# A change to a kernel

A Trainium2 kernel in raw Bass. Each change is traced through the code before it is run; then its result is given, and at the end why.

## The inputs

From the reference program:

~~~python
D_MODEL = 1024
BATCH = 1
SEQ = 256
DEPTH = 1
DEC_BATCH = 8
DEC_SEQ = 1
PAST_LEN = 2048
PAGE_SIZE = 128
EPS = 1e-6
GDN_HEADS = 8
GDN_DK = 128
GDN_DV = 128
CONV_W = 4
GDN_CHUNK = 64
MLA_HEADS = 8
Q_LORA = 512
KV_LORA = 512
NOPE_DIM = 128
ROPE_DIM = 64
V_DIM = 128
ROPE_THETA = 10000.0
Q_BLOCK = 128
MLA_SCALE = (NOPE_DIM + ROPE_DIM) ** -0.5
D_FF = 4 * D_MODEL
QKV_WIDTH = GDN_HEADS * (2 * GDN_DK + GDN_DV)
Z_WIDTH = GDN_HEADS * GDN_DV
LATENT_WIDTH = KV_LORA + ROPE_DIM
GATE_WIDTH = 2 * D_MODEL
OFF_Z = QKV_WIDTH
OFF_BETA = OFF_Z + Z_WIDTH
OFF_DECAY = OFF_BETA + GDN_HEADS
OFF_QDOWN = OFF_DECAY + GDN_HEADS
OFF_KVDOWN = OFF_QDOWN + Q_LORA
OFF_GATES = OFF_KVDOWN + LATENT_WIDTH
IN_WIDTH = OFF_GATES + GATE_WIDTH
IN_SPLITS = (OFF_Z, OFF_BETA, OFF_DECAY, OFF_QDOWN, OFF_KVDOWN, OFF_GATES)
kernel_name = 'hybrid_gdn_mla_gated_decoder_step'
~~~

The reference program's inputs, by name, type and shape:

~~~text
x_prompt: float32 [1, 256, 1024]
x_sample: float32 [8, 1, 1024]
cache_mla: float32 [1, 160, 128, 576]
state_gdn: float32 [1, 8, 8, 128, 128]
state_conv: float32 [1, 8, 3, 3072]
page_table: int32 [8, 16]
norm_mix: float32 [1, 1024]
w_in: float32 [1, 1024, 7248]
conv_w: float32 [1, 4, 3072]
a_log: float32 [1, 8]
dt_bias: float32 [1, 8]
gdn_norm: float32 [1, 128]
q_a_norm: float32 [1, 512]
w_uq: float32 [1, 512, 1536]
kv_a_norm: float32 [1, 512]
w_uk: float32 [1, 512, 1024]
w_uv: float32 [1, 512, 1024]
q_norm_nope: float32 [1, 128]
q_norm_rope: float32 [1, 64]
k_norm_nope: float32 [1, 128]
k_norm_rope: float32 [1, 64]
w_ya: float32 [1, 1024, 1024]
w_yb: float32 [1, 1024, 1024]
w_o: float32 [1, 1024, 1024]
norm_mlp: float32 [1, 1024]
w_up: float32 [1, 1024, 4096]
w_down: float32 [1, 4096, 1024]
~~~

## The kernel

This version passes the check below. Parts that the changes do not touch are left out, as marked.

~~~python
from contextlib import ExitStack
import numpy as np
import concourse.bass as bass
from concourse import mybir
F32 = mybir.dt.float32
F32R = mybir.dt.float32r
I32 = mybir.dt.int32
ALU = mybir.AluOpType
ACT = mybir.ActivationFunctionType
AX = mybir.AxisListType.X
RMAX = bass.bass_isa.ReduceOp.max
P = 128
D = 1024
TP = 256
NS = 8
T = TP + NS
KC = D // P
H = 8
EPS = 1e-6
SCALE = (128 + 64) ** -0.5
LAT = 512
ROPE = 64
LW = LAT + ROPE
PAST = 2048
PAGE = 128
PAGES = PAST // PAGE
NT = NS * PAGES
NG = NT // 4
OFF_BETA = 4096
OFF_QDOWN = OFF_BETA + 16
OFF_KV = OFF_QDOWN + 512
OFF_ROPE = OFF_KV + LAT
OFF_GATES = OFF_KV + LW
CONVW = 4
FF = 4 * D
CH = 128
LEVELS = 7
_at = 0
def _col(n):
    global _at
    a = _at
    _at += n
    return slice(a, _at)
C_ID, C_BD, C_ROT, C_ONE = _col(P), _col(P), _col(P), _col(P)
C_COS, C_SIN = _col(T), _col(T)
C_INCL, C_STRICT = _col(P), _col(P)
C_LVL = [_col(P) for _ in range(LEVELS)]
C_NEG = _col(3 * P)
C_ZW = _col(32)
C_ZP = _col(16)
C_RSC = _col(1)
C_RSG = _col(1)
C_ALL = _at
def constants():
# ... lines 55 to 63 left out
    c[:, C_COS] = np.tile(np.cos(ang).T, (4, 1))
    c[:, C_SIN] = np.tile(np.sin(ang).T, (4, 1))
# ... lines 66 to 79 left out
PR_CONV, PR_MIX, PR_QA, PR_KVA, PR_MLP, PR_GDN, PR_QN, PR_KN, PR_QR, PR_KR, PR_ALL = 0, 96, 104, 108, 112, 120, 121, 122, 123, 124, 125
SIDE = (["params", "x_sum", "kv_sum", "rope_raw", "decay_raw", "kr_sum", "qd_sum", "kr_rot", "nope_rows", "rope_rows"]
        + [f"nope{h}" for h in range(16)] + [f"rope{p}" for p in range(4)] + [f"rot{p}" for p in range(4)]
        + [f"row{k}" for k in range(6)])
SIDE_A = (["bg0", "bg1"] + [f"br{h}" for h in range(H)] + [f"gr{h}" for h in range(H)] + ["l2rows"] + [f"l2b{c}" for c in range(16)]
# ... lines 85 to 93 left out
SIDE_B = [f"rw{g}" for g in range(6)] + [f"cs{g}" for g in range(6)] + [f"vt{g}" for g in range(4)]
def a_count(name):
    return SIDE_A.index(name) + 1
def b_count(name):
    return SIDE_B.index(name) + 1
def side(name):
    return SIDE.index(name) + 1
FRONT_DONE = [("qeff_ready", 3), ("snew_ready", 1), ("yb_read", H), ("rows_out", 32)]
def build(nc, I, O):
    C_in, ctx = I["consts"], ExitStack()
    with ctx:
        sems = {}
        def S(name):
            if name not in sems:
                sems[name] = ctx.enter_context(nc.semaphore(name))
            return sems[name]
        taken = {}
        def place(name, shape, dt, off):
            off = (off + 31) // 32 * 32
            n = int(np.prod(shape[1:])) * 4
            taken[name] = (off, off + n)
            with ExitStack() as scope:
                if off:
                    scope.enter_context(nc.sbuf_tensor(f"below_{name}", [P, off // 4], F32))
                buffer = scope.enter_context(nc.sbuf_tensor(name, shape, dt))
            return buffer, off + n
# ... lines 120 to 127 left out
        qeff, o = place("qeff", [P, NS, 5, H], F32, o)
# ... lines 129 to 135 left out
        PERSIST = o
        ukh, o = place("ukh", [P, 4, D], F32R, o)
        ukl, o = place("ukl", [P, 4, D], F32R, o)
        ATT = o
# ... lines 140 to 146 left out
        QH = o
# ... lines 148 to 151 left out
        XN = o
# ... lines 153 to 199 left out
        LT = o
# ... lines 201 to 207 left out
        PROJ = o
# ... lines 209 to 227 left out
        x2n, _ = place("x2n", [P, KC, T], F32, taken["mT"][0])
        rel, o = place("rel", [P, 2, 4, T], F32, o)
        hsq, o = place("hsq", [P, 4, T], F32, o)
        ytok, o = place("ytok", [P, 3, D], F32, o)
        assert o <= 212800, o
        Hl, o = place("Hl", [P, 32, T], F32R, taken["yb"][0])
        assert o <= ATT
        o = ATT
        craw, o = place("craw", [P, 8, LW], F32, o)
        cTh, o = place("cTh", [P, 5, 512], F32R, o)
        cTl, o = place("cTl", [P, 5, 512], F32R, o)
        nath, o = place("nath", [P, 2, 4, 512], F32R, o)
        natl, o = place("natl", [P, 2, 4, 512], F32R, o)
        ksq, o = place("ksq", [P, 2, D], F32, o)
        qst, o = place("qst", [P, 5, P], F32R, o)
        pst, o = place("pst", [P, 2, 4, P], F32R, o)
        kss, o = place("kss", [P, 2, 4, H], F32, o)
        rk, o = place("rk", [P, 2, 4, H], F32, o)
        ssc, o = place("ssc", [P, 2, 4, H], F32, o)
        smax, o = place("smax", [P, 4, H], F32, o)
        pex, o = place("pex", [P, 2, 4, H], F32, o)
        mhalf, o = place("mhalf", [P, 4, H], F32, o)
        ssb, o = place("ssb", [48, 512], F32, o)
        sparts, o = place("sparts", [P, 4, 2, H], F32, o)
        pvs, o = place("pvs", [16, 512], F32, o)
        mall, o = place("mall", [P, NG, H], F32, o)
        lall, o = place("lall", [P, NG, H], F32, o)
        accT, o = place("accT", [P, NG, 4, H], F32, o)
        wall, o = place("wall", [P, NG, H], F32, o)
        mfin, o = place("mfin", [P, 3, NS, H], F32, o)
        lfin, o = place("lfin", [P, 2, NS, H], F32, o)
        gate, o = place("gate", [1, 1], F32, o)
# ... lines 260 to 264 left out
        ps = ctx.enter_context(nc.psum_tensor("ps", [P, 8, 512], F32))
# ... lines 266 to 281 left out
        NF = len(front)
        NP = NF
        NM = NP + 24
        QP = KC + 32
        QM = QP + 48
        wya, wyb, wo, wup, wdn = (I[n][0].rearrange("(c p) n -> p c n", p=P) for n in ("w_ya", "w_yb", "w_o", "w_up", "w_down"))
        UK = 4
        landed = []
        tot = [0] * 4
        for n, parts in enumerate(front):
            tot[n % 4] += 16 * len(parts)
            landed.append(tot[n % 4])
        landed_end = list(tot)
        def landed_later(ns, r):
            return landed_end[ns % 4] + 16 * ((ns - NF) // 4 + 1) + 16 * r
        def hi_of(n):
            return ukh[:, :, (n - UK) * 512:(n - UK + 1) * 512] if n in (UK, UK + 1) else wh[:, n % 2]
        def lo_of(n):
            return ukl[:, :, (n - UK) * 512:(n - UK + 1) * 512] if n in (UK, UK + 1) else wl[:, n % 2]
        trp = ps[:, 4:6, :].rearrange("p b n -> p (b n)")[:, 0:640].rearrange("p (c n) -> p c n", c=5)
        stp = ps[:, 6, 0:256].rearrange("p (t n) -> p t n", t=4)
        pvt = ps[:, 7, 0:64].rearrange("p (c n) -> p c n", c=4)
        def n_par(u):
            return u % 2
        def kps(u):
            return ps[:, 2 * (u % 2):2 * (u % 2) + 2, :]
        def b_bank(k):
            return ps[:, 4 + k % 4] if k < 12 else ps[:, k % 4]
        SPREAD = [SIDE_A[4 * k:min(4 * k + 4, SIDE_A.index("l2rows"))] for k in range(5)]
        def wait(eng, name, value):
            if not isinstance(value, int) or value > 0:
                eng.wait_ge(S(name), value)
        block = ctx.enter_context(nc.Block())
        @block.sync
        def _(sp):
# ... lines 317 to 338 left out
            def page(u, n):
                pg = sp.value_load(ptab[0:1, bass.ds(n, 1)] if not isinstance(n, int) else ptab[0:1, n:n + 1], min_val=0, max_val=I["cache_mla"].shape[1] - 1)
                sp.dma_start(craw[:, u, :], I["cache_mla"][0][bass.ds(pg, 1), :, :].rearrange("o p n -> p (o n)")).then_inc(S(f"page_landed{u}"), 16)
# ... lines 342 to 346 left out
            with sp.Fori(0, NT // 8 - 1) as i:
                for u in range(8):
# ... lines 349 to 351 left out
                    page(u, 8 * i + (u + 8))
            sp.wait_ge(S("k_done"), NT)
            sp.wait_ge(S("qk_done"), NG)
            sp.wait_ge(S("nat_hi"), NT)
            sp.wait_ge(S("nat_lo"), NT)
            sp.dma_start(scrow[:], I["state_conv"][0].rearrange("b w n -> (b w) n")).then_inc(S("scrow_landed"), 16)
            def load(ns, r, src):
                sp.wait_ge(S("w_hi"), ns - 3 + 4 * r)
                sp.wait_ge(S("w_lo"), ns - 3 + 4 * r)
                sp.dma_start(wraw[:, ns % 4], src).then_inc(S(f"w_landed{ns % 4}"), 16)
            def load_body(ns, r, w, col):
                for u in range(4):
                    load(ns + u, r, w[:, 4 * (u % 2):4 * (u % 2) + 4, bass.ds(col + 512 * (u // 2), 512)])
# ... lines 365 to 393 left out
        def _(g):
            nc.gpsimd.memset(wmisc[:], 0.0).then_inc(S("wmisc_clear"), 1)
            nc.gpsimd.memset(qeff[0:64, :, 4, :], 0.0).then_inc(S("qeff_clear"), 1)
            g.wait_ge(S("chunk_done"), 4 * NF)
            for c in range(4):
                i = nc.gpsimd.tensor_tensor(ukf[:, c, :], ukh[:, c, :].bitcast(F32), ukl[:, c, :].bitcast(F32), ALU.add)
            i.then_inc(S("ukf_ready"), 1)
            g.wait_ge(S("side_read"), len(SIDE))
            g.dma_start(O["rows_prompt"][0, 0].rearrange("(t p) n -> p t n", p=P), ltok[:, 0:2, :]).then_inc(S("rows_out"), 16)
            g.dma_start(O["rows_sample"][0, :, 0, :], ltok[0:NS, 2, :]).then_inc(S("rows_out"), 16)
            for w, val in FRONT_DONE:
                g.wait_ge(S(w), val)
            nc.gpsimd.memset(qst[:].bitcast(F32), 0.0).then_inc(S("att_clear"), 1)
            nc.gpsimd.memset(pst[:].bitcast(F32), 0.0).then_inc(S("att_clear"), 1)
            nc.gpsimd.memset(mhalf[:], -0.5).then_inc(S("att_clear"), 1)
            g.wait_ge(S("att_clear"), 3)
            def group(gg, y):
                g.wait_ge(S("ms_ready"), gg + 1)
                nc.gpsimd.tensor_tensor(rk[:, y], kss[:, y], mhalf[:], ALU.pow).then_inc(S("rk_ready"), 1)
                g.wait_ge(S("s_ready"), gg + 1)
                nc.gpsimd.tensor_tensor(gate[:], mhalf[0:1, 0, 0:1], mhalf[0:1, 0, 0:1], ALU.add)
                nc.gpsimd.partition_all_reduce(smax[:].rearrange("p t h -> p (t h)"), ssc[:, y].rearrange("p t h -> p (t h)"), P, RMAX).then_inc(S("smax_ready"), 1)
            with g.Fori(0, NG // 2) as i:
                for y in range(2):
                    group(2 * i + y, y)
            g.wait_ge(S("yb_ready"), 1)
            nc.gpsimd.memset(rw[:], 0.0).then_inc(S("rw_clear"), 1)
            def low_part(ns, r):
                g.wait_ge(S("w_hi"), ns + 1 + 4 * r)
                nc.gpsimd.tensor_tensor(wl[:, ns % 2], wraw[:, ns % 4], wh[:, ns % 2].bitcast(F32), ALU.subtract).then_inc(S("w_lo"), 1)
            g.wait_ge(S("w_lo"), NP + 12)
            for k in range(12):
# ... lines 426 to 429 left out
            nc.gpsimd.tensor_copy(T_[:], idb)
            nc.gpsimd.tensor_copy(U_[:], idb).then_inc(S("tu_ready"), 1)
            g.wait_ge(S("dt_exp"), 1)
            g.wait_ge(S("a_read"), a_count("br7"))
            nc.gpsimd.tensor_tensor(lT[:].rearrange("p (h n) i -> p h (n i)", n=2), dt_[:].rearrange("p (h n) i -> p h (n i)", n=2), br[:, :, 0:TP], ALU.mult).then_inc(S("lt_half"), 1)
            g.wait_ge(S("lt_half"), 1)
            nc.gpsimd.tensor_tensor(lT[:], lT[:], consts[:, C_STRICT].unsqueeze(1).to_broadcast([P, 16, CH]), ALU.mult).then_inc(S("lt_half"), 1)
            g.wait_ge(S("b_read"), b_count("vt3"))
            for u in range(16):
                i = nc.gpsimd.tensor_scalar(vt[:, u, :], vt[:, u, :], bg[:, u % 2, u // 2:u // 2 + 1], None, ALU.mult)
            i.then_inc(S("vb_ready"), 1)
            nc.gpsimd.tensor_copy(sm[:, 7].rearrange("p (s h) -> p s h", h=H), br[:, :, TP:T].rearrange("p h s -> p s h")).then_inc(S("beta_sample"), 1)
            g.wait_ge(S("a_read"), a_count("qk3"))
            g.wait_ge(S("eg_ready"), 1)
            nc.gpsimd.tensor_tensor(proj[:, 0:8, 0:TP], proj[:, 0:8, 0:TP], eg[:, :, 0:TP], ALU.mult).then_inc(S("qg_scaled"), 1)
            g.wait_ge(S("a_read"), a_count("urow"))
            for b in range(NS):
                if b >= 2:
                    g.wait_ge(S("a_done"), a_count(f"out{b - 2}_1"))
                nc.gpsimd.tensor_tensor(umask[b % 2][:], urow[:, 1, :].unsqueeze(1).to_broadcast([64, H, P]),
                                        consts[0:64, C_ID.start + 8 * b:C_ID.start + 8 * b + 8].unsqueeze(2).to_broadcast([64, H, P]), ALU.mult).then_inc(S("umask_ready"), 1)
            nc.gpsimd.tensor_copy(Bh[:], yb[:]).then_inc(S("yb_hi"), 1)
            g.wait_ge(S("yb_hi"), 1)
            nc.gpsimd.tensor_tensor(Bl[:], yb[:], Bh[:].bitcast(F32), ALU.subtract).then_inc(S("yb_split"), 1)
            for k in range(4):
                low_part(NM + k, 0)
        @block.scalar
        def _(act):
# ... lines 458 to 470 left out
            def hi(n):
                act.wait_ge(S(f"w_landed{n % 4}"), landed[n])
                before = {0: 0, 1: 0, UK: 1, UK + 1: 1, UK + 2: UK - 1, UK + 3: UK}.get(n, n - 1)
                if before:
                    act.wait_ge(S("chunk_done"), 4 * before)
                nc.scalar.activation(hi_of(n), wraw[:, n % 4], ACT.Copy).then_inc(S("w_hi"), 1)
            def square(out, src, sem):
                nc.scalar.activation(out, src, ACT.Square).then_inc(S(sem), 1)
            def sqrt(rows_, w):
                act.wait_ge(S("side_read"), w)
                nc.scalar.activation(rsq[0:rows_, 1], rsq[0:rows_, 0], ACT.Sqrt).then_inc(S("sqrt_done"), 1)
# ... lines 482 to 516 left out
            def turned_out(h):
                act.wait_ge(S("pt_done"), h + 1)
                if h >= 2:
                    act.wait_ge(S("pv_done"), h - 1)
                nc.scalar.activation(pT[:, h % 2, :], ps[:, 2, 0:384], ACT.Copy).then_inc(S("pt_read"), 1)
            for h in range(H):
                act.wait_ge(S("max_ready"), h + 1)
# ... lines 524 to 527 left out
                if h >= 2:
                    turned_out(h - 2)
            turned_out(H - 2)
            turned_out(H - 1)
            for w, val in FRONT_DONE:
                act.wait_ge(S(w), val)
            def split_hi(i, u):
                n = 8 * i + u
                act.wait_ge(S("tr_done"), n + 1)
                nc.scalar.activation(cTh[:, :, 128 * (u % 4):128 * (u % 4) + 128], trp, ACT.Copy).then_inc(S("ct_hi"), 1)
                act.wait_ge(S(f"page_landed{u}"), 16 * i + 16)
                if u % 4 == 0:
                    wait(act, "pv_used", 2 * i + u // 4 - 1)
                nc.scalar.activation(nath[:, u // 4, u % 4, :], craw[:, u, 0:LAT], ACT.Copy).then_inc(S("nat_hi"), 1)
            def body_act(i, first, last):
                for u in range(8):
                    n, y, t = 8 * i + u, u // 4, u % 4
                    prev = not (first and y == 0)
                    if u < 7:
                        split_hi(i, u + 1)
                    elif not last:
                        split_hi(i + 1, 0)
                    if t == 1 and prev:
                        act.wait_ge(S("sub_ready"), 2 * i + y)
                        nc.scalar.activation(pex[:, 1 - y], ssc[:, 1 - y], ACT.Exp).then_inc(S("pex_ready"), 1)
                    if t == 3:
                        act.wait_ge(S("qk_done"), 2 * i + y + 1)
                        nc.scalar.activation(ssb[:], ps[0:48, 6, :], ACT.Copy).then_inc(S("ssb_ready"), 1)
                    act.wait_ge(S("k_done"), n + 1)
                    wait(act, "kss_done", n - 1)
                    nc.scalar.activation(ksq[:, n_par(u)], kps(u), ACT.Square).then_inc(S("ksq_ready"), 1)
                    if t == 2 and prev:
                        act.wait_ge(S("pv_used"), 2 * i + y)
                        wait(act, "pvt_done", 2 * i + y - 1)
                        nc.scalar.activation(pvs[:], ps[0:16, 7, :], ACT.Copy).then_inc(S("pvs_ready"), 1)
            split_hi(0, 0)
            body_act(0, True, False)
# ... lines 565 to 569 left out
            act.wait_ge(S("pv_used"), NG)
            nc.scalar.activation(pvs[:], ps[0:16, 7, :], ACT.Copy).then_inc(S("pvs_ready"), 1)
            act.wait_ge(S("mfin_ready"), 1)
            nc.scalar.activation(wall[:], wall[:], ACT.Exp).then_inc(S("wall_ready"), 1)
            nc.scalar.activation(mfin[:, 2], mfin[:, 1], ACT.Exp).then_inc(S("wall_ready"), 1)
            def hi_at(ns, r):
                act.wait_ge(S(f"w_landed{ns % 4}"), landed_later(ns, r))
                act.wait_ge(S("chunk_done"), 4 * (ns - 1) + 16 * r)
                nc.scalar.activation(wh[:, ns % 2], wraw[:, ns % 4], ACT.Copy).then_inc(S("w_hi"), 1)
            def copy_b(name, dst, src):
                k = SIDE_B.index(name)
                act.wait_ge(S("b_done"), k + 1)
                nc.scalar.activation(dst, src(b_bank(k)), ACT.Copy).then_inc(S("b_read"), 1)
            act.wait_ge(S("pv_used"), NG)
            hi_at(NP, 0)
# ... lines 585 to 598 left out
            def silu(c):
                act.wait_ge(S("conv_done"), c + 1)
                nc.scalar.activation(proj[:, c, 0:TP], ysc[:, c % 4, 0:TP], ACT.Silu).then_inc(S("silu_done"), 1)
# ... lines 602 to 653 left out
            def body_hi(r):
                for u in range(4):
                    hi_at(NM + (u + 2) % 4, r + (u + 2) // 4)
# ... lines 657 to 663 left out
            def relu_group(g, i):
                for j in range(4):
                    act.wait_ge(S("chunk_done"), 4 * (NM + 12 + 2 * g + 1) + j + 1 + 16 * i)
                    if j == 0:
                        act.wait_ge(S("h_split"), 2 * i + g + 1)
                    nc.scalar.activation(rel[:, g, j, :], ps[:, j, 0:T], ACT.Relu).then_inc(S("acc_read"), 1)
# ... lines 670 to 677 left out
        def _(v):
            V = nc.vector
            links = [0]
            def link(ins):
                links[0] += 1
                ins.then_inc(S("dve_link"), 1)
                v.wait_ge(S("dve_link"), links[0])
            def lo(n):
                v.wait_ge(S("w_hi"), n + 1)
                V.tensor_tensor(lo_of(n), wraw[:, n % 4], hi_of(n).bitcast(F32), ALU.subtract).then_inc(S("w_lo"), 1)
            def acc(n, j, q, dst, norm=None):
                v.wait_ge(S("chunk_done"), 4 * n + j + 1)
                if norm is None:
                    V.tensor_copy(dst, ps[:, q % 4, 0:dst.shape[-1]]).then_inc(S("acc_read"), 1)
                else:
                    V.tensor_tensor(dst, ps[:, q % 4, 0:dst.shape[-1]], norm, ALU.mult).then_inc(S("acc_read"), 1)
# ... lines 694 to 708 left out
            def split(src, h_, l_, sem, count=1):
                link(V.tensor_copy(h_, src))
                V.tensor_tensor(l_, src, h_.bitcast(F32), ALU.subtract).then_inc(S(sem), count)
            for c in range(KC):
                v.wait_ge(S("xT_done"), c + 1)
# ... lines 714 to 806 left out
            def probs(h):
                v.wait_ge(S("exp_done"), h + 1)
                link(V.reciprocal(ls[:, h, :], ls[:, h, :]))
                V.tensor_scalar(pr[:, h % 3, 0:128], pr[:, h % 3, 0:128], ls[:, h, 0:1], None, ALU.mult)
                V.tensor_scalar(pr[:, h % 3, 128:384], pr[:, h % 3, 128:384], ls[:, h, 1:2], None, ALU.mult).then_inc(S("p_ready"), 1)
            def out_head(h):
                v.wait_ge(S("pv_done"), h + 1)
                V.tensor_copy(yb[:, h, 0:TP], ps[:, 3, 0:TP]).then_inc(S("yb_read"), 1)
# ... lines 815 to 841 left out
            v.wait_ge(S("qe_done"), H)
            V.tensor_copy(qeff[:, :, 0:4, :], ps[:, 6, 0:256].rearrange("p (c h s) -> p s c h", c=4, h=H)).then_inc(S("qeff_ready"), 1)
            qx = qeff[:, :, 4, :].rearrange("p s (a b) -> p a b s", b=2)
            V.tensor_copy(qx[64:128, :, 1, :], qr[64:128, :, TP:T]).then_inc(S("qeff_ready"), 1)
            v.wait_ge(S("qr64_landed"), 16)
            V.tensor_copy(qx[64:128, :, 0, :], qr64[64:128]).then_inc(S("qeff_ready"), 1)
            v.wait_ge(S("qk_sum"), 1)
            V.tensor_copy(snew[:], ps[:, 7, 0:64]).then_inc(S("snew_ready"), 1)
            v.wait_ge(S("att_clear"), 3)
            def split_lo(i, u):
                n = 8 * i + u
                v.wait_ge(S("ct_hi"), n + 1)
                tok = slice(128 * (u % 4), 128 * (u % 4) + 128)
                V.tensor_tensor(cTl[:, :, tok], trp, cTh[:, :, tok].bitcast(F32), ALU.subtract).then_inc(S("ct_lo"), 1)
                v.wait_ge(S("nat_hi"), n + 1)
                V.tensor_tensor(natl[:, u // 4, u % 4, :], craw[:, u, 0:LAT], nath[:, u // 4, u % 4, :].bitcast(F32), ALU.subtract).then_inc(S("nat_lo"), 1)
            def queries(i, s):
                wait(v, "qk_done", 2 * i)
                V.tensor_copy(qst[:, 0:4, 0:8], qeff[:, s, 0:4, :].rearrange("p o c h -> p (o c) h"))
                V.tensor_copy(qst[:, 4, 32:40], qeff[:, s, 4, :].rearrange("p o h -> p (o h)")).then_inc(S("qst_hi"), 1)
                v.wait_ge(S("qst_hi"), i + 1)
                V.tensor_tensor(qst[:, 0:4, 8:16], qeff[:, s, 0:4, :].rearrange("p o c h -> p (o c) h"), qst[:, 0:4, 0:8].bitcast(F32), ALU.subtract)
                V.tensor_tensor(qst[:, 4, 40:48], qeff[:, s, 4, :].rearrange("p o h -> p (o h)"), qst[:, 4, 32:40].bitcast(F32), ALU.subtract).then_inc(S("qst_ready"), 1)
            def probabilities(gg, y):
                v.wait_ge(S("pex_ready"), gg + 1)
                V.tensor_copy(pst[:, y, :, 0:8], pex[:, y]).then_inc(S("pst_hi"), 1)
                V.tensor_reduce(lall[:, bass.ds(gg, 1), :].rearrange("p o h -> p (o h)"), pex[:, y].rearrange("p t h -> p h t"), AX, ALU.add)
                v.wait_ge(S("pst_hi"), gg + 1)
                V.tensor_tensor(pst[:, y, :, 8:16], pex[:, y], pst[:, y, :, 0:8].bitcast(F32), ALU.subtract).then_inc(S("pst_ready"), 1)
            def maxima(gg, y):
                v.wait_ge(S("smax_ready"), gg + 1)
                m = mall[:, bass.ds(gg, 1), :].rearrange("p o h -> p (o h)")
                V.tensor_reduce(m, smax[:].rearrange("p t h -> p h t"), AX, ALU.max).then_inc(S("mall_ready"), 1)
                v.wait_ge(S("mall_ready"), gg + 1)
                V.tensor_tensor(ssc[:, y], ssc[:, y], mall[:, bass.ds(gg, 1), :].to_broadcast([P, 4, H]), ALU.subtract).then_inc(S("sub_ready"), 1)
            def scaled(gg, y):
                v.wait_ge(S("st_done"), gg + 1)
                parts = ps[:, 6, 0:256].rearrange("p (t n) -> p t n", n=32)[:, :, 0:16]
                V.tensor_reduce(sparts[:].rearrange("p t a h -> p (t a) h"), parts.rearrange("p t (a h) -> p t h a", a=2), AX, ALU.add).then_inc(S("s_parts"), 1)
                v.wait_ge(S("s_parts"), gg + 1)
                v.wait_ge(S("rk_ready"), gg + 1)
                V.tensor_tensor(ssc[:, y], sparts[:, :, 0, :], rk[:, y], ALU.mult).then_inc(S("s_half"), 1)
                v.wait_ge(S("s_half"), gg + 1)
                V.tensor_tensor(ssc[:, y], sparts[:, :, 1, :], ssc[:, y], ALU.add).then_inc(S("s_ready"), 1)
            def body_dve(i, s, first, last):
                queries(i, s)
                for u in range(8):
                    n, y, t = 8 * i + u, u // 4, u % 4
# ... lines 890 to 897 left out
                    v.wait_ge(S("ksq_ready"), n + 1)
                    V.tensor_reduce(kss[:, y, t, :], ksq[:, n_par(u)].rearrange("p (h d) -> p h d", h=H), AX, ALU.add).then_inc(S("kss_done"), 1)
                    if t == 0 and prev:
                        scaled(gp, 1 - y)
# ... lines 902 to 908 left out
            def latent_sum(gg):
                v.wait_ge(S("pvt_done"), gg + 1)
                V.tensor_reduce(accT[:, bass.ds(gg, 1), :, :].rearrange("p o c h -> p (o c) h"), pvt.rearrange("p c (a h) -> p c h a", a=2), AX, ALU.add).then_inc(S("accT_ready"), 1)
            split_lo(0, 0)
            body_dve(0, bass.ds(0, 1), True, False)
# ... lines 914 to 925 left out
            V.tensor_tensor(wall[:].rearrange("p (s g) h -> p s g h", g=4), mall[:].rearrange("p (s g) h -> p s g h", g=4),
                            mfin[:, 0].unsqueeze(2).to_broadcast([P, NS, 4, H]), ALU.subtract)
            V.tensor_tensor(mfin[:, 1], sn, mfin[:, 0], ALU.subtract).then_inc(S("mfin_ready"), 1)
            v.wait_ge(S("wall_ready"), 2)
            link(V.tensor_tensor(lall[:], lall[:], wall[:], ALU.mult))
            V.tensor_reduce(lfin[:, 0], lall[:].rearrange("p (s g) h -> p s h g", g=4), AX, ALU.add).then_inc(S("lpart_ready"), 1)
            link(V.tensor_tensor(accT[:], accT[:], wall[:].unsqueeze(2).to_broadcast([P, NG, 4, H]), ALU.mult))
            V.tensor_reduce(olat[:].rearrange("p s c h -> p s (c h)"), accT[:].rearrange("p (s g) c h -> p s (c h) g", g=4), AX, ALU.add)
# ... lines 934 to 940 left out
            def lo_at(ns, r):
                v.wait_ge(S("w_hi"), ns + 1 + 4 * r)
                V.tensor_tensor(wl[:, ns % 2], wraw[:, ns % 4], wh[:, ns % 2].bitcast(F32), ALU.subtract).then_inc(S("w_lo"), 1)
            lo_at(NP, 0)
            lo_at(NP + 1, 0)
            v.wait_ge(S("yb_sample"), 1)
            V.tensor_copy(yb[:, :, TP:T], ps[:, 7, 0:64].rearrange("p (h s) -> p h s", h=H)).then_inc(S("yb_ready"), 1)
            def a_bank(name):
                k = SIDE_A.index(name)
                v.wait_ge(S("a_done"), k + 1)
                return ps[:, 4 + k % 4]
            def group_out(g, i):
                for j in range(4):
                    v.wait_ge(S("chunk_done"), 4 * (NP + 2 * g + 1) + j + 1 + 16 * i)
                    V.tensor_tensor(proj[:, bass.ds(8 * i + 4 * g + j, 1), :].rearrange("p o n -> p (o n)"), ps[:, j, 0:T], rx[:], ALU.mult).then_inc(S("acc_read"), 1)
# ... lines 956 to 980 left out
            def conv(c):
                if c >= 4:
                    v.wait_ge(S("silu_done"), c - 3)
                y, x = ysc[:, c % 4], proj[:, c]
                w_ = [par[:, PR_CONV + 24 * k + c:PR_CONV + 24 * k + c + 1] for k in range(CONVW)]
                link(V.tensor_scalar(y[:, 0:TP], x[:, 0:TP], w_[3], None, ALU.mult))
                for back in range(1, CONVW):
                    ins = V.scalar_tensor_tensor(y[:, back:TP], x[:, 0:TP - back], w_[3 - back], y[:, back:TP], ALU.mult, ALU.add)
                    if back < CONVW - 1:
                        link(ins)
                ins.then_inc(S("conv_done"), 1)
            def tap(k):
                return par[:, PR_CONV + 24 * k:PR_CONV + 24 * k + 24].unsqueeze(2).to_broadcast([P, 24, NS])
            def sample_conv():
                v.wait_ge(S("b_read"), b_count("cs5"))
                xs = proj[:, 0:24, TP:T]
                link(V.tensor_tensor(xs, xs, tap(3), ALU.mult))
                for k in range(CONVW - 1):
                    link(V.tensor_tensor(sconv[:], csT[:].rearrange("p c (s w) -> p c s w", w=3)[:, :, :, k], tap(k), ALU.mult))
                    ins = V.tensor_tensor(xs, xs, sconv[:], ALU.add)
                    if k < 2:
                        link(ins)
                ins.then_inc(S("sconv_done"), 1)
            def spread_out(name):
                b_, n = a_bank(name), int(name[2:])
                if name.startswith("bg"):
                    V.tensor_copy(bg[:, n, :], b_[:, 0:64]).then_inc(S("a_read"), 1)
                else:
                    V.tensor_copy((br if name.startswith("br") else gr)[:, n, :], b_[:, 0:T]).then_inc(S("a_read"), 1)
# ... lines 1010 to 1023 left out
            V.tensor_copy(cols[:, 0], bg[:, :, 32:40]).then_inc(S("gr_ready"), 1)
            V.tensor_tensor(cols[:, 1], gr[:, :, 0:TP].rearrange("p h (n i) -> p n h i", n=2)[:, :, :, CH - 1], bg[:, :, 32:40], ALU.subtract).then_inc(S("kdiff_ready"), 1)
            for h in range(H):
                for n in range(2):
# ... lines 1028 to 1031 left out
            def newton(rows_, dst, k, scale, sem):
                v.wait_ge(S("sqrt_done"), k)
                r = rsq[0:rows_]
                link(V.reciprocal(r[:, 1], r[:, 1]))
                link(V.tensor_tensor(r[:, 2], r[:, 1], r[:, 1], ALU.mult))
                link(V.tensor_tensor(r[:, 2], r[:, 2], r[:, 0], ALU.mult))
                link(V.tensor_scalar(r[:, 2], r[:, 2], -0.5, 1.5, ALU.mult, ALU.add))
                V.scalar_tensor_tensor(dst, r[:, 1], scale, r[:, 2], ALU.mult, ALU.mult).then_inc(S(sem), 1)
# ... lines 1040 to 1062 left out
            def small(k):
                return sm[:, k].rearrange("p (s h) -> p s h", h=H)
            v.wait_ge(S("tu_ready"), 1)
            for s_ in range(LEVELS):
# ... lines 1067 to 1071 left out
                for g in range(4):
                    us = slice(4 * g, 4 * g + 4)
                    if s_ < LEVELS - 1:
                        b_ = a_bank(f"t{s_}_{g}")
                        V.tensor_tensor(T_[:, us, :], T_[:, us, :], b_.rearrange("p (u n) -> p u n", u=4), ALU.subtract).then_inc(S("a_read"), 1)
                    b_ = a_bank(f"u{s_}_{g}")
                    V.tensor_tensor(U_[:, us, :], U_[:, us, :], b_.rearrange("p (u n) -> p u n", u=4), ALU.subtract).then_inc(S("a_read"), 1)
            v.wait_ge(S("a_read"), a_count(f"u{LEVELS - 1}_3"))
            for g in range(2):
# ... lines 1081 to 1108 left out
            def sample_of(c0):
                return proj[:, c0:c0 + 8, TP:T].rearrange("p h s -> p s h")
# ... lines 1111 to 1149 left out
            def merged(r, g, out):
                for j in range(4):
                    v.wait_ge(S("chunk_done"), 4 * (NM + 4 * r + 2 * g + 1) + j + 1)
                    out(4 * g + j, ps[:, j, 0:T])
            def gated_b(c, b_):
                V.tensor_tensor(mT[:, c, :], b_, proj[:, 40 + c, :], ALU.mult).then_inc(S("acc_read"), 1)
            def gated_a(c, b_):
                V.tensor_tensor(mtmp[:, c % 4, :], b_, proj[:, 32 + c, :], ALU.mult).then_inc(S("acc_read"), 1)
                v.wait_ge(S("acc_read"), QM + 8 + c + 1)
                V.tensor_tensor(mT[:, c, :], mT[:, c, :], mtmp[:, c % 4, :], ALU.add).then_inc(S("m_part"), 1)
            def residual(c, b_):
                V.tensor_tensor(xT[:, c, :], xT[:, c, :], b_, ALU.add).then_inc(S("acc_read"), 1)
            def split_m(g):
                v.wait_ge(S("m_part"), 4 * g + 4)
                cs = slice(4 * g, 4 * g + 4)
                split(mT[:, cs, :], Bh[:, cs, :], Bl[:, cs, :], "m_ready")
            def split_x2(g):
                v.wait_ge(S("acc_read"), QM + 16 + 4 * g + 4)
                cs = slice(4 * g, 4 * g + 4)
                link(V.tensor_tensor(x2n[:, cs, :], xT[:, cs, :], par[:, PR_MLP + 4 * g:PR_MLP + 4 * g + 4].unsqueeze(2).to_broadcast([P, 4, T]), ALU.mult))
                split(x2n[:, cs, :], Ah[:, cs, :], Al[:, cs, :], "h_split")
# ... lines 1171 to 1227 left out
        def _(pe):
# ... lines 1229 to 1231 left out
            def begin(name):
                k = side(name) - 1
                if k >= 4:
                    pe.wait_ge(S("side_read"), k - 3)
                return ps[:, 4 + k % 4]
            def bank(q):
                if q >= 4:
                    pe.wait_ge(S("acc_read"), q - 3)
                return ps[:, q % 4]
# ... lines 1241 to 1255 left out
            for c in range(KC):
                b = bank(c)
                for t in range(2):
                    nc.tensor.transpose(b[:, 128 * t:128 * t + 128], xtok[:, t, 128 * c:128 * c + 128], ident)
                nc.tensor.transpose(b[:, TP:T], xtok[0:NS, 2, 128 * c:128 * c + 128], ident[0:NS, 0:NS]).then_inc(S("xT_done"), 1)
            pe.wait_ge(S("params_landed"), 16 * 12)
            nc.tensor.transpose(begin("params")[:, 0:PR_ALL], prow[0:PR_ALL, :], ident[0:PR_ALL, 0:PR_ALL]).then_inc(S("side_done"), 1)
            def sum_of(name, c0, n, last=True):
                b = begin(name)
                for c in range(n):
                    i = mm(b[:, 0:T], ones, sq[:, c0 + c, :], start=c == 0, stop=c == n - 1)
                i.then_inc(S("side_done"), 1)
            def window(r, n):
                return consts[:, C_ZW.start + 15 - r:C_ZW.start + 15 - r + n]
            def head_sums(b, r0):
                for h in range(H):
                    i = mm(b[0:16, 0:T], window(r0 + h, 16), sq[:, h, :], start=r0 == 8 and h == 0, stop=r0 == 0 and h == H - 1)
                return i
# ... lines 1274 to 1340 left out
            def scores(h):
                if h >= 2:
                    pe.wait_ge(S("sc_read"), h - 1)
                b = ps[:, h % 2]
                r = slice(64 * (h % 2), 64 * (h % 2) + 64)
                mm(b[:, 0:128], qn[:, h, 0:128], kn[:, h, 0:128], start=True, stop=False)
                mm(b[:, 0:128], qr[r, h // 2, 0:128], krT[r, 0:128], start=False, stop=True)
                mm(b[:, 128:384], qn[:, h, 128:256], kn[:, h, 0:256], start=True, stop=False)
                mm(b[:, 128:384], qr[r, h // 2, 128:256], krT[r, 0:256], start=False, stop=True).then_inc(S("sc_done"), 1)
            def transposed(h):
                pe.wait_ge(S("p_ready"), h + 1)
                if h >= 1:
                    pe.wait_ge(S("pt_read"), h)
                for j in range(3):
                    i = nc.tensor.transpose(ps[:, 2, 128 * j:128 * j + 128], pr[:, h % 3, 128 * j:128 * j + 128], ident)
                i.then_inc(S("pt_done"), 1)
            def weighed(h):
                pe.wait_ge(S("pt_read"), h + 1)
                if h >= 1:
                    pe.wait_ge(S("yb_read"), h)
                b, hd = ps[:, 3], slice(128 * h, 128 * h + 128)
                mm(b[:, 0:128], vtok[:, 0, hd], pT[:, h % 2, 0:128], start=True, stop=True)
                mm(b[:, 128:256], vtok[:, 0, hd], pT[:, h % 2, 128:256], start=True, stop=False)
                mm(b[:, 128:256], vtok[:, 1, hd], pT[:, h % 2, 256:384], start=False, stop=True).then_inc(S("pv_done"), 1)
# ... lines 1365 to 1389 left out
            def turned(h):
                if h >= 2:
                    pe.wait_ge(S("ukT_read"), h - 1)
                for c in range(4):
                    i = nc.tensor.transpose(ps[:, 4 + h % 2, 128 * c:128 * c + 128], ukf[:, c, 128 * h:128 * h + 128], ident)
                i.then_inc(S("ukT_done"), 1)
# ... lines 1396 to 1402 left out
                i.then_inc(S("qe_done"), 1)
            pe.wait_ge(S("qk_ready"), 1)
            mm(ps[:, 7, 0:64], ones, qk[:, 0], start=True, stop=False)
            mm(ps[:, 7, 0:64], ones, qk[:, 1], start=False, stop=True).then_inc(S("qk_sum"), 1)
            for w, val in FRONT_DONE:
                pe.wait_ge(S(w), val)
            def transposes(i, u):
                n = 8 * i + u
                pe.wait_ge(S(f"page_landed{u}"), 16 * i + 16)
                wait(pe, "ct_lo", n)
                for c in range(4):
                    nc.tensor.transpose(ps[:, 4, 128 * c:128 * c + 128], craw[:, u, 128 * c:128 * c + 128], ident)
                nc.tensor.transpose(ps[:, 5, 0:128], craw[:, u, LW - 128:LW], ident).then_inc(S("tr_done"), 1)
            def keys(i, u, columns_of=None):
                n = 8 * i + u
                tok = slice(128 * (u % 4), 128 * (u % 4) + 128)
                pe.wait_ge(S("ct_lo"), n + 1)
                wait(pe, "ksq_ready", n - 1)
                for half_ in range(2):
                    out, cols = kps(u)[:, half_], slice(512 * half_, 512 * half_ + 512)
                    for c in range(4):
                        if columns_of is not None and half_ == 1 and c == 2:
                            pe.wait_ge(S("ssb_ready"), columns_of + 1)
                        if columns_of is not None and half_ == 1 and c == 3:
                            wait(pe, "pvs_ready", columns_of)
                        mm(out, cTh[:, c, tok], ukh[:, c, cols], start=c == 0, stop=False)
                        mm(out, cTh[:, c, tok], ukl[:, c, cols], start=False, stop=False)
                        k = mm(out, cTl[:, c, tok], ukh[:, c, cols], start=False, stop=c == 3)
                k.then_inc(S("k_done"), 1)
            def query_products(gg, i):
                pe.wait_ge(S("qst_ready"), i + 1)
                wait(pe, "s_ready", gg)
                for c in range(5):
                    mm(ps[:, 6, :], qst[:, c, :], cTh[:, c, :], start=c == 0, stop=False)
                    k = mm(ps[:, 6, :], qst[:, c, :], cTl[:, c, :], start=False, stop=c == 4)
                k.then_inc(S("qk_done"), 1)
            def score_columns(gg):
                for t in range(4):
                    k = nc.tensor.transpose(stp[:, t, 0:48], ssb[:, 128 * t:128 * t + 128], ident[0:48, 0:48])
                k.then_inc(S("st_done"), 1)
            def weigh(gg, y):
                pe.wait_ge(S("pst_ready"), gg + 1)
                wait(pe, "accT_ready", gg)
                for t in range(4):
                    mm(ps[:, 7, :], pst[:, y, t, :], nath[:, y, t, :], start=t == 0, stop=False)
                    k = mm(ps[:, 7, :], pst[:, y, t, :], natl[:, y, t, :], start=False, stop=t == 3)
                k.then_inc(S("pv_used"), 1)
            def latent_columns():
                for c in range(4):
                    k = nc.tensor.transpose(pvt[:, c, :], pvs[:, 128 * c:128 * c + 128], ident[0:16, 0:16])
                k.then_inc(S("pvt_done"), 1)
            def body_pe(i, first, last):
                for u in range(8):
                    n, y, t = 8 * i + u, u // 4, u % 4
                    prev = not (first and y == 0)
                    if t == 3:
                        pe.wait_ge(S("ct_lo"), n + 1)
                        query_products(2 * i + y, i)
                    if u < 7:
# ... lines 1462 to 1487 left out
            def unit_at(ns, r, mh, ml, first, last, drained=None, bank0=0):
                pe.wait_ge(S("w_lo"), ns + 1 + 4 * r)
                for j in range(4):
                    if first and drained is not None:
                        pe.wait_ge(S("acc_read"), drained + j)
                    out = ps[:, bank0 + j, 0:T]
                    for kc in range(4):
                        w_hi, w_lo = wh[:, ns % 2, kc, 128 * j:128 * j + 128], wl[:, ns % 2, kc, 128 * j:128 * j + 128]
                        mm(out, w_hi, mh[:, kc, :], start=first and kc == 0, stop=False)
                        mm(out, w_hi, ml[:, kc, :], start=False, stop=False)
                        k = mm(out, w_lo, mh[:, kc, :], start=False, stop=last and kc == 3)
                    k.then_inc(S("chunk_done"), 1)
            def body(ns, r, q0, mh, ml, beside=None):
                for u in range(4):
                    ks = slice(4 * (u % 2), 4 * (u % 2) + 4)
                    unit_at(ns + u, r, mh[:, ks], ml[:, ks], u % 2 == 0, u % 2 == 1, q0 + 2 * u - 3)
                    if beside:
                        beside(u)
# ... lines 1506 to 1508 left out
            def begin_a(name):
                k = SIDE_A.index(name)
                if k >= 4:
                    pe.wait_ge(S("a_read"), k - 3)
                else:
                    pe.wait_ge(S("b_read"), b_count("cs5"))
                return ps[:, 4 + k % 4]
            def begin_b(name):
                k = SIDE_B.index(name)
                if k >= 4:
                    pe.wait_ge(S("b_read"), k - 3)
                return b_bank(k)
            def a_done(k):
                k.then_inc(S("a_done"), 1)
            def b_done(k):
                k.then_inc(S("b_done"), 1)
            def rows_of_state(g):
                b = begin_b(f"rw{g}")
                for c in range(4):
                    k = nc.tensor.transpose(b[0:11, 128 * c:128 * c + 128], proj[:, 4 * g + c, TP - 3:T], ident)
                b_done(k)
            def columns_of_state(g):
                b = begin_b(f"cs{g}")
                for c in range(4):
                    k = nc.tensor.transpose(b[:, 24 * c:24 * c + 24], scrow[:, 128 * (4 * g + c):128 * (4 * g + c) + 128], ident[0:24, 0:24])
                b_done(k)
            def spread(name):
                n = int(name[2:])
                if name.startswith("bg"):
                    a_done(nc.tensor.transpose(begin_a(name)[:, 0:64], rw[:, CH * n:CH * n + CH], ident[0:64, 0:64]))
                else:
                    col = C_ID.start + n + (32 if name.startswith("gr") else 0)
                    a_done(mm(begin_a(name)[:, 0:T], consts[0:64, col:col + 1].to_broadcast([64, P]), rw[:], start=True, stop=True))
# ... lines 1542 to 1578 left out
            def four(name, g, product):
                b = begin_a(name)
                for w in range(4):
                    k = product(b[:, CH * w:CH * w + CH], 4 * g + w)
                a_done(k)
            def chunk(c0, u):
                return proj[:, c0 + u // 2, CH * (u % 2):CH * (u % 2) + CH]
# ... lines 1586 to 1620 left out
            def second_output(out, h):
                mm(out, st[:, h, :], chunk(0, 2 * h + 1), start=True, stop=False)
                return mm(out, uu[:, h, :], aqT[:, 2 * h + 1, :], start=False, stop=True)
# ... lines 1624 to 1663 left out
            def first_up(u):
                if u == 0:
                    pe.wait_ge(S("xsq_ready"), 1)
                    b = begin_a("x2_sum")
                    for c in range(KC):
                        k = mm(b[:, 0:T], ones, xsq[:, c, :], start=c == 0, stop=c == KC - 1)
                    a_done(k)
                    pe.wait_ge(S("h_split"), 2)
# ... lines 1672 to 1688 left out
INPUTS = ["x_prompt", "x_sample", "cache_mla", "state_gdn", "state_conv", "page_table", "norm_mix", "w_in", "conv_w", "a_log",
          "dt_bias", "gdn_norm", "q_a_norm", "w_uq", "kv_a_norm", "w_uk", "w_uv", "q_norm_nope", "q_norm_rope", "k_norm_nope",
          "k_norm_rope", "w_ya", "w_yb", "w_o", "norm_mlp", "w_up", "w_down"]
OUTPUTS = [("y_prompt", (1, TP, D)), ("y_sample", (NS, 1, D)), ("rows_prompt", (1, 1, TP, LW)), ("gdn_prompt", (1, 1, H, P, P)),
           ("conv_prompt", (1, 1, CONVW - 1, 3 * D)), ("rows_sample", (1, NS, 1, LW)), ("gdn_sample", (1, NS, H, P, P)),
           ("conv_sample", (1, NS, CONVW - 1, 3 * D))]
def kernel(**inputs):
    import concourse.bacc as bacc
    from concourse.bass_utils import run_bass_kernel_spmd
    nc = bacc.Bacc("TRN2", target_bir_lowering=False, num_devices=1)
    arrays = {n: np.ascontiguousarray(inputs[n]) for n in INPUTS}
    arrays["consts"] = constants()
    I = {n: nc.dram_tensor(n, a.shape, mybir.dt.from_np(a.dtype), kind="ExternalInput").ap() for n, a in arrays.items()}
    O = {n: nc.dram_tensor(n, shape, F32, kind="ExternalOutput").ap() for n, shape in OUTPUTS}
    build(nc, I, O)
    r = run_bass_kernel_spmd(nc, [arrays], core_ids=[0])
    return tuple(r.results[0][n] for n, _ in OUTPUTS)
~~~

## The check

Each version is built for the chip and then run in the instruction-level simulator with its race detector on. The run must end, and the outputs must be finite and agree with the reference within bounds. A version can fail by a data race, a semaphore race, a deadlock, NaN or inf, wrong values, a read of memory that it has not written, or a refusal by the build. The simulator fills memory that was never written with NaN and refuses most reads of bytes that still belong to an earlier tile.

## Change 1, to the kernel above

~~~diff
--- before.py
+++ after.py
@@ -234,12 +234,13 @@
         assert o <= ATT
         o = ATT
         craw, o = place("craw", [P, 8, LW], F32, o)
-        cTh, o = place("cTh", [P, 5, 512], F32R, o)
-        cTl, o = place("cTl", [P, 5, 512], F32R, o)
+        cTh, o = place("cTh", [P, 4, 512], F32R, o)
+        cTl, o = place("cTl", [P, 4, 512], F32R, o)
+        cTr, o = place("cTr", [P, 5, 512], F32, o)
         nath, o = place("nath", [P, 2, 4, 512], F32R, o)
         natl, o = place("natl", [P, 2, 4, 512], F32R, o)
         ksq, o = place("ksq", [P, 2, D], F32, o)
-        qst, o = place("qst", [P, 5, P], F32R, o)
+        qst, o = place("qst", [P, 5, 32], F32, o)
         pst, o = place("pst", [P, 2, 4, P], F32R, o)
         kss, o = place("kss", [P, 2, 4, H], F32, o)
         rk, o = place("rk", [P, 2, 4, H], F32, o)
@@ -247,7 +248,7 @@
         smax, o = place("smax", [P, 4, H], F32, o)
         pex, o = place("pex", [P, 2, 4, H], F32, o)
         mhalf, o = place("mhalf", [P, 4, H], F32, o)
-        ssb, o = place("ssb", [48, 512], F32, o)
+        ssb, o = place("ssb", [P, 512], F32, o)
         sparts, o = place("sparts", [P, 4, 2, H], F32, o)
         pvs, o = place("pvs", [16, 512], F32, o)
         mall, o = place("mall", [P, NG, H], F32, o)
@@ -299,7 +300,7 @@
         def lo_of(n):
             return ukl[:, :, (n - UK) * 512:(n - UK + 1) * 512] if n in (UK, UK + 1) else wl[:, n % 2]
         trp = ps[:, 4:6, :].rearrange("p b n -> p (b n)")[:, 0:640].rearrange("p (c n) -> p c n", c=5)
-        stp = ps[:, 6, 0:256].rearrange("p (t n) -> p t n", t=4)
+        stp = ps[:, 6, :].rearrange("p (t n) -> p t n", t=4)
         pvt = ps[:, 7, 0:64].rearrange("p (c n) -> p c n", c=4)
         def n_par(u):
             return u % 2
@@ -403,7 +404,7 @@
             g.dma_start(O["rows_sample"][0, :, 0, :], ltok[0:NS, 2, :]).then_inc(S("rows_out"), 16)
             for w, val in FRONT_DONE:
                 g.wait_ge(S(w), val)
-            nc.gpsimd.memset(qst[:].bitcast(F32), 0.0).then_inc(S("att_clear"), 1)
+            nc.gpsimd.memset(qst[:], 0.0).then_inc(S("att_clear"), 1)
             nc.gpsimd.memset(pst[:].bitcast(F32), 0.0).then_inc(S("att_clear"), 1)
             nc.gpsimd.memset(mhalf[:], -0.5).then_inc(S("att_clear"), 1)
             g.wait_ge(S("att_clear"), 3)
@@ -534,7 +535,13 @@
             def split_hi(i, u):
                 n = 8 * i + u
                 act.wait_ge(S("tr_done"), n + 1)
-                nc.scalar.activation(cTh[:, :, 128 * (u % 4):128 * (u % 4) + 128], trp, ACT.Copy).then_inc(S("ct_hi"), 1)
+                tok = slice(128 * (u % 4), 128 * (u % 4) + 128)
+                if u % 4 == 0:
+                    wait(act, "qk_done", 2 * i + u // 4)
+                nc.scalar.activation(cTr[:, :, tok], trp, ACT.Copy).then_inc(S("ct_raw"), 1)
+                act.wait_ge(S("ct_raw"), n + 1)
+                wait(act, "k_done", n - 3)
+                nc.scalar.activation(cTh[:, :, tok], cTr[:, 0:4, tok], ACT.Copy).then_inc(S("ct_hi"), 1)
                 act.wait_ge(S(f"page_landed{u}"), 16 * i + 16)
                 if u % 4 == 0:
                     wait(act, "pv_used", 2 * i + u // 4 - 1)
@@ -552,7 +559,7 @@
                         nc.scalar.activation(pex[:, 1 - y], ssc[:, 1 - y], ACT.Exp).then_inc(S("pex_ready"), 1)
                     if t == 3:
                         act.wait_ge(S("qk_done"), 2 * i + y + 1)
-                        nc.scalar.activation(ssb[:], ps[0:48, 6, :], ACT.Copy).then_inc(S("ssb_ready"), 1)
+                        nc.scalar.activation(ssb[:], ps[:, 6, :], ACT.Copy).then_inc(S("ssb_ready"), 1)
                     act.wait_ge(S("k_done"), n + 1)
                     wait(act, "kss_done", n - 1)
                     nc.scalar.activation(ksq[:, n_par(u)], kps(u), ACT.Square).then_inc(S("ksq_ready"), 1)
@@ -852,16 +859,13 @@
                 n = 8 * i + u
                 v.wait_ge(S("ct_hi"), n + 1)
                 tok = slice(128 * (u % 4), 128 * (u % 4) + 128)
-                V.tensor_tensor(cTl[:, :, tok], trp, cTh[:, :, tok].bitcast(F32), ALU.subtract).then_inc(S("ct_lo"), 1)
+                V.tensor_tensor(cTl[:, :, tok], cTr[:, 0:4, tok], cTh[:, :, tok].bitcast(F32), ALU.subtract).then_inc(S("ct_lo"), 1)
                 v.wait_ge(S("nat_hi"), n + 1)
                 V.tensor_tensor(natl[:, u // 4, u % 4, :], craw[:, u, 0:LAT], nath[:, u // 4, u % 4, :].bitcast(F32), ALU.subtract).then_inc(S("nat_lo"), 1)
             def queries(i, s):
                 wait(v, "qk_done", 2 * i)
                 V.tensor_copy(qst[:, 0:4, 0:8], qeff[:, s, 0:4, :].rearrange("p o c h -> p (o c) h"))
-                V.tensor_copy(qst[:, 4, 32:40], qeff[:, s, 4, :].rearrange("p o h -> p (o h)")).then_inc(S("qst_hi"), 1)
-                v.wait_ge(S("qst_hi"), i + 1)
-                V.tensor_tensor(qst[:, 0:4, 8:16], qeff[:, s, 0:4, :].rearrange("p o c h -> p (o c) h"), qst[:, 0:4, 0:8].bitcast(F32), ALU.subtract)
-                V.tensor_tensor(qst[:, 4, 40:48], qeff[:, s, 4, :].rearrange("p o h -> p (o h)"), qst[:, 4, 32:40].bitcast(F32), ALU.subtract).then_inc(S("qst_ready"), 1)
+                V.tensor_copy(qst[:, 4, 8:16], qeff[:, s, 4, :].rearrange("p o h -> p (o h)")).then_inc(S("qst_ready"), 1)
             def probabilities(gg, y):
                 v.wait_ge(S("pex_ready"), gg + 1)
                 V.tensor_copy(pst[:, y, :, 0:8], pex[:, y]).then_inc(S("pst_hi"), 1)
@@ -876,8 +880,7 @@
                 V.tensor_tensor(ssc[:, y], ssc[:, y], mall[:, bass.ds(gg, 1), :].to_broadcast([P, 4, H]), ALU.subtract).then_inc(S("sub_ready"), 1)
             def scaled(gg, y):
                 v.wait_ge(S("st_done"), gg + 1)
-                parts = ps[:, 6, 0:256].rearrange("p (t n) -> p t n", n=32)[:, :, 0:16]
-                V.tensor_reduce(sparts[:].rearrange("p t a h -> p (t a) h"), parts.rearrange("p t (a h) -> p t h a", a=2), AX, ALU.add).then_inc(S("s_parts"), 1)
+                V.tensor_reduce(sparts[:].rearrange("p t a h -> p t (a h)"), stp.rearrange("p t (c n) -> p t n c", c=4)[:, :, 0:16, :], AX, ALU.add).then_inc(S("s_parts"), 1)
                 v.wait_ge(S("s_parts"), gg + 1)
                 v.wait_ge(S("rk_ready"), gg + 1)
                 V.tensor_tensor(ssc[:, y], sparts[:, :, 0, :], rk[:, y], ALU.mult).then_inc(S("s_half"), 1)
@@ -1409,7 +1412,7 @@
             def transposes(i, u):
                 n = 8 * i + u
                 pe.wait_ge(S(f"page_landed{u}"), 16 * i + 16)
-                wait(pe, "ct_lo", n)
+                wait(pe, "ct_raw", n)
                 for c in range(4):
                     nc.tensor.transpose(ps[:, 4, 128 * c:128 * c + 128], craw[:, u, 128 * c:128 * c + 128], ident)
                 nc.tensor.transpose(ps[:, 5, 0:128], craw[:, u, LW - 128:LW], ident).then_inc(S("tr_done"), 1)
@@ -1432,13 +1435,15 @@
             def query_products(gg, i):
                 pe.wait_ge(S("qst_ready"), i + 1)
                 wait(pe, "s_ready", gg)
-                for c in range(5):
-                    mm(ps[:, 6, :], qst[:, c, :], cTh[:, c, :], start=c == 0, stop=False)
-                    k = mm(ps[:, 6, :], qst[:, c, :], cTl[:, c, :], start=False, stop=c == 4)
+                pe.wait_ge(S("ct_raw"), 4 * gg + 4)
+                for c in range(4):
+                    mm(ps[32 * c:32 * c + 32, 6, :], qst[:, c, :], cTr[:, c, :], start=True, stop=False)
+                for t in range(4):
+                    k = mm(ps[32 * t:32 * t + 32, 6, 128 * t:128 * t + 128], qst[:, 4, :], cTr[:, 4, 128 * t:128 * t + 128], start=False, stop=True)
                 k.then_inc(S("qk_done"), 1)
             def score_columns(gg):
                 for t in range(4):
-                    k = nc.tensor.transpose(stp[:, t, 0:48], ssb[:, 128 * t:128 * t + 128], ident[0:48, 0:48])
+                    k = nc.tensor.transpose(stp[:, t, :], ssb[:, 128 * t:128 * t + 128], ident)
                 k.then_inc(S("st_done"), 1)
             def weigh(gg, y):
                 pe.wait_ge(S("pst_ready"), gg + 1)
~~~

### Trace

1. The hunks, in order.
 - Placement: `cTh`, `cTl` shrink to 4 chunks; `cTr` [P,5,512] F32 is new; `qst` becomes [P,5,32] F32; `ssb` takes 128 partitions.
 - `stp` covers all of bank 6 as 4 × 128 columns.
 - The GpSimd memset of `qst` loses its bitcast.
 - `split_hi`: copies `trp` to `cTr` (`ct_raw`), then `cTr` to `cTh` (`ct_hi`), with new waits on `qk_done` and `k_done`.
 - The `ssb` copy reads `ps[:, 6, :]`.
 - `split_lo` subtracts from `cTr`; `queries` loses the low halves and `qst_hi`; `scaled` reduces over four quadrants.
 - PE: `transposes` waits on `ct_raw`; `query_products` writes four 32-partition slices; `score_columns` transposes 128 × 128.

2. Space. `cTh` and `cTl` each give back 2048 bytes, `cTr` takes 10240, and `qst` falls from 2560 to 640. `ssb` still takes 2048 bytes on every partition. Net growth is 4224 bytes. The printed part of the attention set is 18432 + 8192 + 8192 + 10240 + 16384 + 16384 + 8192 + 640 + 4096 plus about 14 KiB of small buffers, near 102 KiB above `ATT`. `ATT` itself cannot be formed from the printed lines, so the total stays open. The left-out asserts near the placement cannot be judged.

3. Overlays after attention. `nath` moves up by 6144 bytes and everything from `pst` on by 4224. SP starts later loads after `k_done` NT, `qk_done` NG, `nat_hi` and `nat_lo`. Does `cTr` have a reader that these miss? PE reads end at `qk_done`. ACT and DVE reads precede `ct_lo`, which `keys` awaits before `k_done`. The new buffer is covered. Live tail buffers move up, away from storage starting at `ATT`; their upper neighbours are in left-out lines.

4. First write of `cTr`. ACT has waited on all of `FRONT_DONE` before `split_hi(0, 0)`. Its source `trp` is 640 columns over banks 4 and 5; `transposes(0,0)` writes 512 + 128 columns and then raises `tr_done` to 1. All bytes read are written. Output and source are both [128,5,128].

5. Reuse of `trp`. `transposes` for page n waits for `ct_raw` at n. For n=1 that is 1, after ACT's copy of page 0. Does DVE still read `trp`? `split_lo` now reads `cTr[:, 0:4, tok]`, so ACT is the only reader. No PSUM conflict in banks 4 and 5.

6. Reuse of `cTr`. Page 4 overwrites the columns of page 0. At u=4, i=0, ACT waits for `qk_done` ≥ 1, which says group 0 is read. DVE's reads of pages 0 to 3: before group 0's products PE waits for `ct_lo` ≥ 4, so `qk_done` carries them. Page 8 (i=1,u=0) waits for 2; page 20 (i=2,u=4) waits for 5; the last group, page 124, waits for 31. Pages 5 to 7 are later on ACT's queue, under the same wait. Closed.

7. Reuse of `cTh` and `cTl`. ACT waits for `k_done` ≥ n-3: for page 4 this is 1, so `keys` of page 0 has finished, and `keys` waited on `ct_lo` ≥ 1, covering DVE's read of `cTh`. DVE overwrites `cTl` after `ct_hi` ≥ 5, which follows the same wait. `query_products` no longer reads either. For n < 4 the value is ≤ 0 and `wait` skips it. ACT's read of `cTr` after its own write is held by `ct_raw` ≥ n+1.

8. Deadlock question: ACT's new wait at u=4. `body_act` at u=3 calls `split_hi(i, 4)` before its own t=3 work. It first needs `tr_done` 5. In `body_pe` the t=3 `query_products` stands before the `if u < 7:` part (inside partly left out). The product needs `ct_lo` 4, `ct_raw` 4, `qst_ready` 1 and `s_ready` 0, none of which depends on page 4. A middle group needs `s_ready` gg, from `scaled` at t=0, before ACT reaches t=3's blocking call. The `k_done` wait looks four pages back. No cycle appears in printed lines.

9. Page refills. SP's waits before `page(u, ...)` are left out. `nat_lo` still follows `ct_hi` and hence the PE transposes, so a wait on it still covers all readers of `craw`.

10. `qst`. The memset clears [P,5,32] before `att_clear` 3, for which DVE waits. `queries` writes columns 0:8 of chunks 0 to 3 and 8:16 of chunk 4; the rest stays zero. The increment is on the second copy; VectorE is strict FIFO by the Trainium skill's PSUM page, and each element op drains its pipe before the next unless relaxed, with the completion increment on the later one. The two write different bytes and neither reads the other. Rewriting waits for `qk_done` ≥ 2i. No remaining printed line waits on `qst_hi`.

11. Legality of the products. Stationary [128,32] F32 and moving [128,512] F32 give 32 partitions × one bank. Starts are 0, 32, 64, 96, which the Trainium skill's TensorE page allows as column tiles. Both operands are F32, and `mm` already takes F32 `ones` and `sq`.

12. Accumulation. Each `start=True` acts on bank 6 × quadrant c only, by the Trainium skill's PSUM rules, so the four groups do not clear one another. It writes all 512 columns and sets their bits. The rope product t then has `start=False` in quadrant t, columns 128t to 128t+127, and adds. No product with `stop=True` addresses the columns outside this block; on the chip `last_mm` has no effect.

13. Values. Row n of quadrant c holds chunk c's nope part for n 0:8. Rows 8:16 are zero plus rope in the block c=t. After the transpose, `stp[:, t, 32c+n]` is that value for tokens of page t. The reduction over c gives n 0:8 the full nope sum and 8:16 the rope score once. `sparts` takes them as a=0 and a=1; the first is scaled by `rk`, the second added. This matches the old layout, and unsplit F32 is no less precise.

14. Bank 6 and `ssb`. All 128 partitions are written before the copy. The transposes follow `ssb_ready` through `keys`. `scaled` reads columns that the four transposes filled, after `st_done`. The next group's products wait for `s_ready` ≥ gg, after that read; the next `ssb` write waits for those products, so after `st_done`. The reduce input is partition plus three free dims, as before.

15. Weighing. The riskiest access is ACT's overwrite of `cTr` while PE and DVE may read it; `wait(act, "qk_done", 2 * i + u // 4)` closes it, with `ct_lo` carried along. Remaining doubt lies in left-out placement asserts and in the builder's handling of F32 column tiles. The forecast is a pass.

Verdict before the run: it passes the check (chance of passing: 80 in 100).

### Result

The version passed the check. It also gave the right result on a Trainium2 chip.

## Why change 1 passed

A near version failed with a data race:

~~~text
PsumBankConflict: PSUM bank conflict (core 0): DVE READ(ps) and the earlier Activation READ(ps) both use PSUM bank 4, partitions 0-31, and nothing orders them: the earlier instruction is Activation instruction #64 and engine DVE is only synchronized with Activation instructions through #63.
Prior Instruction I-924 : ACT Activation out=[dt.float32@cTr_set:[[2560, 128], [512, 5], [1, 128]]] in=[dt.float32@ps_set+2048:[[4096, 128], [1, 640]], 0, 1, 0] func=ActivationFunctionType.Copy  update:S[ct_raw]++1
[cut]
~~~

From that version to this one:

~~~diff
--- before.py
+++ after.py
@@ -537,8 +537,10 @@
                 act.wait_ge(S("tr_done"), n + 1)
                 tok = slice(128 * (u % 4), 128 * (u % 4) + 128)
-                nc.scalar.activation(cTh[:, :, tok], trp[:, 0:4], ACT.Copy).then_inc(S("ct_hi"), 1)
                 if u % 4 == 0:
                     wait(act, "qk_done", 2 * i + u // 4)
                 nc.scalar.activation(cTr[:, :, tok], trp, ACT.Copy).then_inc(S("ct_raw"), 1)
+                act.wait_ge(S("ct_raw"), n + 1)
+                wait(act, "k_done", n - 3)
+                nc.scalar.activation(cTh[:, :, tok], cTr[:, 0:4, tok], ACT.Copy).then_inc(S("ct_hi"), 1)
                 act.wait_ge(S(f"page_landed{u}"), 16 * i + 16)
                 if u % 4 == 0:
@@ -858,5 +860,5 @@
                 v.wait_ge(S("ct_hi"), n + 1)
                 tok = slice(128 * (u % 4), 128 * (u % 4) + 128)
-                V.tensor_tensor(cTl[:, :, tok], trp[:, 0:4], cTh[:, :, tok].bitcast(F32), ALU.subtract).then_inc(S("ct_lo"), 1)
+                V.tensor_tensor(cTl[:, :, tok], cTr[:, 0:4, tok], cTh[:, :, tok].bitcast(F32), ALU.subtract).then_inc(S("ct_lo"), 1)
                 v.wait_ge(S("nat_hi"), n + 1)
                 V.tensor_tensor(natl[:, u // 4, u % 4, :], craw[:, u, 0:LAT], nath[:, u // 4, u % 4, :].bitcast(F32), ALU.subtract).then_inc(S("nat_lo"), 1)
@@ -1411,5 +1413,4 @@
                 n = 8 * i + u
                 pe.wait_ge(S(f"page_landed{u}"), 16 * i + 16)
-                wait(pe, "ct_lo", n)
                 wait(pe, "ct_raw", n)
                 for c in range(4):
~~~

The most fragile place is the reading of `trp` in PSUM banks 4 and 5. The page data now feeds three SBUF buffers, `cTr`, `cTh` and `cTl`, and it is tempting to keep ACT and DVE both reading PSUM, as the kernel before the change does.

In the near version ACT copied `trp[:, 0:4]` to `cTh` and raised `ct_hi`, then read `trp` again for `cTr`. DVE waited only for `ct_hi` and read `trp[:, 0:4]` for `cTl`. Nothing ordered that read with ACT's second one. The message names this: ACT instruction I-924, writing `cTr` and updating `ct_raw`, against a DVE read of bank 4, partitions 0-31, with DVE synchronized only through Activation #63. The part shown does not print the DVE instruction; the `cTl` subtraction is the likely one.

The rule is in the message and on the PSUM page: two engines on one bank and quadrant must be ordered, reads against reads included.

Here ACT reads `trp` once, waits for `ct_raw` at n + 1, and makes `cTh` from `cTr[:, 0:4, tok]`. DVE also subtracts from `cTr`. With DVE out of banks 4 and 5, `wait(pe, "ct_raw", n)` alone protects the next transposes. `wait(act, "qk_done", 2 * i + u // 4)` and `wait(act, "k_done", n - 3)` guard reuse of `cTr` and `cTh`.

The trace in hindsight. The forecast was right. Step 5 decided it: ACT is the only reader of `trp`. Steps 6 and 7 close the reuse of the SBUF copies; their waits recount correctly (1, 2, 5 and 31; `k_done` 1 for page 4).

Step 10 is false in "drains its pipe before the next unless relaxed". The Vector page does not tie the drain to an ordering mode; what it excepts is a next instruction that is not held. It also denies that the drain is a visibility fence, from measurements under the default relaxed mode.

Step 11 rested on the unprinted `mm` and on unprinted types of `ones` and `sq`. Steps 2 and 3 left the space total and neighbours open, and step 8 leaned on partly printed `body_pe`. The result settles these for this version: it builds, ends and gives right values, on the chip as well.

To carry over. When a change adds a second PSUM read on one engine, check that another engine's wait covers the last of those reads and not just the first; reads against reads in one bank and quadrant need ordering too.
